# HGRN2 scan: query staging and prefix products, assembly of the intra-tile score matrix, and output accumulation

A Trainium2 kernel in Tile, reviewed for correctness before it was run.

## The reference

~~~python
import jax, jax.numpy as jnp
from jax import lax
import numpy as np
D_MODEL = 1024
BATCH = 1
SEQ = 128
DEPTH = 1
DEC_BATCH = 1
DEC_SEQ = 1024
PAST_LEN = 128
GRID_W = 64
MLA_HEADS = 8
Q_LORA = 384
KV_LORA = 256
QK_NOPE = 64
QK_ROPE = 32
V_DIM = 64
QK_SCALE = (QK_NOPE + QK_ROPE) ** -0.5
QBLK = 128
ROPE_BASE = 10000.0
HG_HEADS = 8
HG_DK = 64
HG_DV = 64
CHUNK = 16
D_FF = 2816
EPS = 1e-6
N_MOD = 9
MLA_W = MLA_HEADS * V_DIM
HG_KW = HG_HEADS * HG_DK
HG_W = HG_HEADS * HG_DV
IN_SPLITS = (Q_LORA, KV_LORA, QK_ROPE, HG_KW, HG_KW, HG_KW, HG_W, HG_W, D_MODEL, D_MODEL)
D_IN = Q_LORA + KV_LORA + QK_ROPE + 3 * HG_KW + 2 * HG_W + 2 * D_MODEL
kernel_name = "hybrid_mla_hgrn2_prefix_dit_step"
def rmsnorm(x, g):
    xf = x.astype(jnp.float32)
    xf = xf * lax.rsqrt(jnp.mean(xf * xf, axis=-1, keepdims=True) + EPS)
    return (xf * g.astype(jnp.float32)).astype(x.dtype)
def modulate(x, g, shift, scale):
    return rmsnorm(x, g) * (1.0 + scale) + shift
def swiglu(h, w1, w3, w2):
    return (jax.nn.silu(h @ w1) * (h @ w3)) @ w2
def axial_rope(x):
    T = x.shape[1]
    rows = T // GRID_W
    row = jnp.repeat(jnp.arange(rows), GRID_W).astype(jnp.float32)
    col = jnp.tile(jnp.arange(GRID_W), rows).astype(jnp.float32)
    half = QK_ROPE // 2
    quarter = half // 2
    inv = ROPE_BASE ** (-jnp.arange(quarter, dtype=jnp.float32) / quarter)
    shape = (1, T) + (1,) * (x.ndim - 3) + (quarter,)
    def rot(xa, pos):
        ang = pos[:, None] * inv
        c = jnp.cos(ang).reshape(shape).astype(x.dtype)
        s = jnp.sin(ang).reshape(shape).astype(x.dtype)
        x1, x2 = xa[..., :quarter], xa[..., quarter:]
        return jnp.concatenate([x1 * c - x2 * s, x2 * c + x1 * s], axis=-1)
    return jnp.concatenate([rot(x[..., :half], row), rot(x[..., half:], col)], axis=-1)
def mla_attention(q_nope, q_rope, k_nope, k_rope, v):
    B, Tq = q_nope.shape[:2]
    nb = Tq // QBLK
    def block(qs):
        qn, qr = qs
        s = jnp.einsum('bqhd,bkhd->bhqk', qn, k_nope) + jnp.einsum('bqhr,bkr->bhqk', qr, k_rope)
        p = jax.nn.softmax(s.astype(jnp.float32) * QK_SCALE, axis=-1).astype(v.dtype)
        return jnp.einsum('bhqk,bkhd->bqhd', p, v)
    qn = q_nope.reshape(B, nb, QBLK, MLA_HEADS, QK_NOPE).transpose(1, 0, 2, 3, 4)
    qr = q_rope.reshape(B, nb, QBLK, MLA_HEADS, QK_ROPE).transpose(1, 0, 2, 3, 4)
    o = lax.map(block, (qn, qr))
    return o.transpose(1, 0, 2, 3, 4).reshape(B, Tq, MLA_HEADS * V_DIM)
def hgrn2_chunked(q, k, logf, v, s0):
    B, T, H, DK = q.shape
    DV = v.shape[-1]
    n = T // CHUNK
    qc = q.reshape(B, n, CHUNK, H, DK)
    kc = k.reshape(B, n, CHUNK, H, DK)
    vc = v.reshape(B, n, CHUNK, H, DV)
    b = jnp.cumsum(logf.reshape(B, n, CHUNK, H, DK), axis=2)
    mask = jnp.tril(jnp.ones((CHUNK, CHUNK), dtype=bool))[:, :, None, None]
    diff = b[:, :, :, None] - b[:, :, None, :]
    decay = jnp.where(mask, jnp.exp(jnp.where(mask, diff, 0.0)), 0.0)
    A = jnp.einsum('bntshk,bnthk,bnshk->bnhts', decay, qc, kc)
    o_intra = jnp.einsum('bnhts,bnshv->bnthv', A, vc)
    g = b[:, :, -1]
    dS = jnp.einsum('bnshk,bnshv->bnhkv', kc * jnp.exp(g[:, :, None] - b), vc)
    def step(S, inp):
        gj, dSj = inp
        return jnp.exp(gj)[..., None] * S + dSj, S
    s_final, S_prev = lax.scan(step, s0.astype(jnp.float32),
                               (g.transpose(1, 0, 2, 3), dS.transpose(1, 0, 2, 3, 4)))
    S_prev = S_prev.transpose(1, 0, 2, 3, 4)
    o_inter = jnp.einsum('bnthk,bnhkv->bnthv', qc * jnp.exp(b), S_prev)
    return (o_intra + o_inter).reshape(B, T, H, DV), s_final
def token_mixer(h, cache, lb, w_in, q_norm_g, w_qb, kv_norm_g, w_kvb, w_up_attn, hg_norm_g, w_up_rec, w_out):
    B, T, _ = h.shape
    f32 = jnp.float32
    split_idx = [int(i) for i in np.cumsum(IN_SPLITS)[:-1]]
    qc, kvc, kr, hq, hf_f, hf_b, hi, hgate, ga, gr = jnp.split(h @ w_in, split_idx, axis=-1)
    q = (rmsnorm(qc, q_norm_g) @ w_qb).reshape(B, T, MLA_HEADS, QK_NOPE + QK_ROPE)
    q_nope, q_rope = q[..., :QK_NOPE], q[..., QK_NOPE:]
    ckv = rmsnorm(kvc, kv_norm_g)
    if cache is None:
        ckv_all, kr_all = ckv, kr
        s0 = jnp.zeros((B, 2, HG_HEADS, HG_DK, HG_DV), f32)
    else:
        cache_ckv, cache_kr, cache_state = cache
        q_rope = axial_rope(q_rope)
        ckv_all = jnp.concatenate([cache_ckv, ckv], axis=1)
        kr_all = jnp.concatenate([cache_kr, axial_rope(kr)], axis=1)
        s0 = cache_state.astype(f32)
    kv = (ckv_all @ w_kvb).reshape(B, ckv_all.shape[1], MLA_HEADS, QK_NOPE + V_DIM)
    o_attn = mla_attention(q_nope, q_rope, kv[..., :QK_NOPE], kr_all, kv[..., QK_NOPE:])
    heads = lambda t, d: t.reshape(B, T, HG_HEADS, d).astype(f32)
    flip = lambda t: jnp.flip(t, axis=1)
    q_h = jax.nn.silu(heads(hq, HG_DK))
    v_h = heads(hi, HG_DV)
    lb_h = lb.reshape(2, HG_HEADS, HG_DK)
    f_fw = lb_h[0] + (1.0 - lb_h[0]) * jax.nn.sigmoid(heads(hf_f, HG_DK))
    f_bw = lb_h[1] + (1.0 - lb_h[1]) * jax.nn.sigmoid(heads(hf_b, HG_DK))
    o_fw, s_fw = hgrn2_chunked(q_h, 1.0 - f_fw, jnp.log(f_fw), v_h, s0[:, 0])
    o_bw, s_bw = hgrn2_chunked(flip(q_h), flip(1.0 - f_bw), flip(jnp.log(f_bw)), flip(v_h), s0[:, 1])
    o_rec = rmsnorm(o_fw + flip(o_bw), hg_norm_g) * jax.nn.silu(heads(hgate, HG_DV))
    o_rec = o_rec.reshape(B, T, HG_W).astype(h.dtype)
    merged = jax.nn.sigmoid(ga) * (o_attn @ w_up_attn) + jax.nn.sigmoid(gr) * (o_rec @ w_up_rec)
    out = merged @ w_out
    if cache is None:
        return out, (ckv, kr, jnp.stack([s_fw, s_bw], axis=1).astype(h.dtype))
    return out, None
def trunk_layer(x, mod, cache, lb, norm_g, ffn1, ffn2, mixer_w):
    m = [mod[:, i][:, None, :] for i in range(N_MOD)]
    x = x + 0.5 * m[2] * swiglu(modulate(x, norm_g[0], m[0], m[1]), *ffn1)
    mix, ctx = token_mixer(modulate(x, norm_g[1], m[3], m[4]), cache, lb, *mixer_w)
    x = x + m[5] * mix
    x = x + 0.5 * m[8] * swiglu(modulate(x, norm_g[2], m[6], m[7]), *ffn2)
    return x, ctx
def setup_inputs(seed: int = 0) -> dict:
    key = jax.random.key(seed)
    ks = list(jax.random.split(key, 32))
    D = D_MODEL
    def nrm(shape, s=1.0):
        return s * jax.random.normal(ks.pop(), shape, jnp.float32)
    def gain(shape):
        return 1.0 + nrm(shape, 0.1)
    return {
        "x_prompt": nrm((BATCH, SEQ, D)),
        "x_sample": nrm((DEC_BATCH, DEC_SEQ, D)),
        "cache_ckv": nrm((DEC_BATCH, DEPTH, PAST_LEN, KV_LORA)),
        "cache_krope": nrm((DEC_BATCH, DEPTH, PAST_LEN, QK_ROPE)),
        "state_hgrn": nrm((DEC_BATCH, DEPTH, 2, HG_HEADS, HG_DK, HG_DV), 0.5),
        "c": nrm((DEC_BATCH, D)),
        "c_ctx": nrm((D,)),
        "w_ada": nrm((DEPTH, D, N_MOD * D), 0.5 * D ** -0.5),
        "b_ada": nrm((DEPTH, N_MOD * D), 0.01),
        "norm_g": gain((DEPTH, 3, D)),
        "ffn1_w1": nrm((DEPTH, D, D_FF), D ** -0.5),
        "ffn1_w3": nrm((DEPTH, D, D_FF), D ** -0.5),
        "ffn1_w2": nrm((DEPTH, D_FF, D), D_FF ** -0.5),
        "ffn2_w1": nrm((DEPTH, D, D_FF), D ** -0.5),
        "ffn2_w3": nrm((DEPTH, D, D_FF), D ** -0.5),
        "ffn2_w2": nrm((DEPTH, D_FF, D), D_FF ** -0.5),
        "w_in": nrm((DEPTH, D, D_IN), D ** -0.5),
        "q_norm_g": gain((DEPTH, Q_LORA)),
        "w_qb": nrm((DEPTH, Q_LORA, MLA_HEADS * (QK_NOPE + QK_ROPE)), Q_LORA ** -0.5),
        "kv_norm_g": gain((DEPTH, KV_LORA)),
        "w_kvb": nrm((DEPTH, KV_LORA, MLA_HEADS * (QK_NOPE + V_DIM)), KV_LORA ** -0.5),
        "w_up_attn": nrm((DEPTH, MLA_W, D), MLA_W ** -0.5),
        "hg_gamma": nrm((2, DEPTH + 1, HG_KW), 0.5),
        "hg_norm_g": gain((DEPTH, HG_DV)),
        "w_up_rec": nrm((DEPTH, HG_W, D), HG_W ** -0.5),
        "w_out": nrm((DEPTH, D, D), D ** -0.5),
        "final_g": gain((D,)),
    }
def reference(x_prompt, x_sample, cache_ckv, cache_krope, state_hgrn, c, c_ctx, w_ada, b_ada, norm_g,
              ffn1_w1, ffn1_w3, ffn1_w2, ffn2_w1, ffn2_w3, ffn2_w2, w_in, q_norm_g, w_qb, kv_norm_g, w_kvb,
              w_up_attn, hg_gamma, hg_norm_g, w_up_rec, w_out, final_g):
    lb_all = jnp.cumsum(jax.nn.softmax(hg_gamma.astype(jnp.float32), axis=1), axis=1)
    xp, xs = x_prompt, x_sample
    new_ckv, new_kr, new_st = [], [], []
    for l in range(DEPTH):
        mod_p = (jax.nn.silu(c_ctx) @ w_ada[l] + b_ada[l]).reshape(1, N_MOD, D_MODEL)
        mod_s = (jax.nn.silu(c) @ w_ada[l] + b_ada[l]).reshape(c.shape[0], N_MOD, D_MODEL)
        ffn1 = (ffn1_w1[l], ffn1_w3[l], ffn1_w2[l])
        ffn2 = (ffn2_w1[l], ffn2_w3[l], ffn2_w2[l])
        mixer_w = (w_in[l], q_norm_g[l], w_qb[l], kv_norm_g[l], w_kvb[l], w_up_attn[l],
                   hg_norm_g[l], w_up_rec[l], w_out[l])
        lb = lb_all[:, l]
        xp, (ckv, kr, st) = trunk_layer(xp, mod_p, None, lb, norm_g[l], ffn1, ffn2, mixer_w)
        new_ckv.append(ckv)
        new_kr.append(kr)
        new_st.append(st)
        xs, _ = trunk_layer(xs, mod_s, (cache_ckv[:, l], cache_krope[:, l], state_hgrn[:, l]), lb,
                            norm_g[l], ffn1, ffn2, mixer_w)
    y_prompt = rmsnorm(xp, final_g)
    y_sample = rmsnorm(xs, final_g)
    new_ckv_arr = jnp.stack(new_ckv, axis=1)
    new_kr_arr = jnp.stack(new_kr, axis=1)
    new_st_arr = jnp.stack(new_st, axis=1)
    return (y_prompt, y_sample, new_ckv_arr, new_kr_arr, new_st_arr)
_drawn_inputs = setup_inputs
def setup_inputs(seed=0):
    import zlib
    import numpy as np
    out = dict(_drawn_inputs(seed))
    spreads = {}
    factors = {'cache_ckv': 8.0,
     'cache_krope': 8.0,
     'state_hgrn': 8.0,
     'b_ada': 2.716,
     'q_norm_g': 8.0,
     'w_qb': 2.747,
     'hg_norm_g': 5.551}
    for name, (base, spread) in spreads.items():
        noise = np.random.default_rng([zlib.crc32(name.encode()), seed]).standard_normal(out[name].shape)
        drawn = base * np.exp(spread * noise) if base else spread * noise
        out[name] = __import__('jax').numpy.asarray(drawn.astype(out[name].dtype))
    for name, factor in factors.items():
        out[name] = (out[name] * factor).astype(out[name].dtype)
    return out
~~~

## The kernel before

This version passed the check below.

Parts that the change does not touch are left out, as marked.

~~~python
from contextlib import ExitStack
from functools import partial
from itertools import chain
import concourse.bass as bass
import concourse.tile as tile
from concourse import mybir
from concourse.bass import ts
F32 = mybir.dt.float32
F32R = mybir.dt.float32r
BF16 = mybir.dt.bfloat16
U8 = mybir.dt.uint8
I32 = mybir.dt.int32
AF = mybir.ActivationFunctionType
ALU = mybir.AluOpType
AX = mybir.AxisListType
PSUM = bass.MemoryType.PSUM
DRAM = bass.MemoryType.DRAM
P = 128
D = 1024
KT = D // P
TL = 1024
TC = 128
T = TL + TC
TW = T + 8
CW = 384
NCH = T // CW
FF = 2816
NF = FF // P
ORDER = (2, 0, 1)
H = 8
EPS = 1e-6
SIDE = (1, 2, 3, 4, 5, 6, 7, 8)
QKS = 96.0 ** -0.5
BK = 32
ROOT = float(0x5F3759DF)
NT = T // P
LB_MIN = 1e-8
QW = T // 4
QUARTERS = [(q * QW, (q + 1) * QW) for q in range(4)]
QS = 3, 0, 1, 2
UP = 4, 5, 6, 7, 0, 1, 2, 3
INTO = 3, 2, 0, 1
PAIRS = (3, 0), (1, 2)
PLAIN = 4, 3
PRODUCTS = (1, 6, 7, 5, 2, 4, 3)
HALF = 2 * QW
HF = NF // 2
SWEEP = (2, 1, 6, 7, 4, 5)
STEPS = len(SWEEP) * HF
CELLS = (0, 0, "st"), (1, 0, "up"), (2, 0, "up"), (0, 1, "ps1"), (1, 1, "dn"), (2, 1, "dn"), (3, 0, "up"), (3, 1, "dn")
CUT = 320
VISITS = {
# ... lines 53 to 62 left out
HEAD = 7
# ... lines 64 to 88 left out
class Trunk:
    def __init__(self, tc, a, o):
        self.tc, self.nc, self.a, self.o = tc, tc.nc, a, o
    def run(self):
        self.part, self.mode, self.chunks = {}, "ffn1", ORDER
        nc, tc, a = self.nc, self.tc, self.a
        with ExitStack() as st:
            self.cp = st.enter_context(tc.tile_pool(name="cp", bufs=1))
            self.wp = st.enter_context(tc.tile_pool(name="wp", bufs=1))
            self.tp = st.enter_context(tc.tile_pool(name="tp", bufs=25))
            self.dp = st.enter_context(tc.tile_pool(name="dp", bufs=1, space=DRAM))
            self.consts()
            self.xs = self.dp.tile([KT, P, T], F32, name="xs")
            self.modt = self.cp.tile([P, 9, KT, 2], F32, name="modt")
            self.gs = self.cp.tile([P, 3, KT, 2], F32, name="gs")
# ... lines 104 to 108 left out
            with tc.tile_pool(name="mp", bufs=1) as mp:
# ... lines 110 to 116 left out
    def start(self):
        nc, a, pp = self.nc, self.a, self.pp
        self.sc = self.cp.tile([P, KT, 32], F32, name="sc")
# ... lines 120 to 184 left out
        def tail():
# ... lines 186 to 189 left out
            for j in range(2):
                pb = pp.tile([P, 2], F32, tag="ps1", bufs=1, name="pb")
                for k in range(KT):
                    nc.tensor.matmul(pb, raw[j][:, k], self.modt[:, 0, k], start=k == 0, stop=k == KT - 1)
                bias = self.cp.tile([P, 2], F32, tag="bias", bufs=6, name="bias")
# ... lines 195 to 216 left out
    def ada_half(self, m, h):
# ... lines 218 to 225 left out
        ps = self.pp.tile([P, P], F32, tag="ps1", bufs=1, name="adap")
# ... lines 227 to 243 left out
        pt = self.pp.tile([P, P], F32, tag="ps1", bufs=1, name="adat")
# ... lines 245 to 256 left out
    def tt(self, dt, name):
        return self.tp.tile([P, TW], dt, tag="T", name=name)
    def consts(self):
        nc, cp, a = self.nc, self.cp, self.a
        self.cc = cp.tile([P, KT, 2], F32, name="cc")
        nc.sync.dma_start(self.cc, a["cc"])
        self.vec = cp.tile([P, 126], F32, name="vec")
        nc.sync.dma_start(self.vec, a["vecs"])
        self.ident = cp.tile([P, P], F32, name="ident")
        nc.sync.dma_start(self.ident, a["ident"])
        self.ones = cp.tile([P, P], F32, name="ones")
        nc.vector.memset(self.ones, 1.0 / D)
        self.onesb = cp.tile([P, 2], F32, name="onesb")
# ... lines 270 to 272 left out
        self.epst = cp.tile([P, 1], F32, name="epst")
# ... lines 274 to 281 left out
        mx = cp.tile([P, 8], F32, name="lbmx")
        e0 = cp.tile([P, 8], F32, name="lbe0")
        e1 = cp.tile([P, 8], F32, name="lbe1")
# ... lines 285 to 291 left out
        self.lb = cp.tile([P, 8], F32, name="lb")
        self.lb1 = cp.tile([P, 8], F32, name="lb1")
# ... lines 294 to 296 left out
    def ffn_pools(self, st):
# ... lines 298 to 300 left out
        self.fp = st.enter_context(tc.tile_pool(name="fp", bufs=1, reuse_waits="tile"))
        self.pp = st.enter_context(tc.tile_pool(name="pp", bufs=1, space=PSUM, reuse_waits="tile"))
    def hl(self, raw, shape, eng=None, pin=lambda i: i):
        wh = self.wp.tile(shape, F32R, tag="wh", bufs=3, name="wh")
        wl = self.wp.tile(shape, F32R, tag="wl", bufs=3, name="wl")
# ... lines 306 to 308 left out
    def load_in(self, i):
        return self.load_w(self.a["w_in"][i], KT, P, eng=self.nc.vector if i in (0, 2, 3) else None)
    def load_w(self, src, kt, m, pin=lambda i: i, eng=None):
        return self.hl(self.load_raw(src, kt, m), [P, kt, m], eng, pin)
    def load_raw(self, src, kt, m):
        raw = self.wp.tile([P, kt, m], F32, tag="raw", bufs=2, name="raw")
        self.nc.sync.dma_start(raw, src)
        return raw
    def ada_pe(self, m, buf):
        nc, a, pin = self.nc, self.a, self.tc.keep_in_program_order
        ws = []
        ps = self.pp.tile([P, 256], F32, tag="ps1", bufs=1, name="adap")
# ... lines 321 to 339 left out
        row = self.fp.tile([P, 256], F32, tag="hf", bufs=self.hfb, name="adar")
        nc.scalar.copy(row, ps)
        self.ada_put(m, row, "ps1")
    def ada_parts(self, ms):
# ... lines 344 to 346 left out
        def load(n):
            m, k = units[n]
            ws.clear()
            for v, tag in enumerate(("wl", "wh", "wl", "wh")):
                w = self.wp.tile([P, D], F32, tag=tag, bufs=3, name="wada")
                nc.sync.dma_start(w, a["w_ada"][(k + v) * P : (k + v + 1) * P, m * D : (m + 1) * D])
                ws.append(w)
        acc = self.fp.tile([P, 256], F32, name="adacc")
        for n, (m, k) in enumerate(units):
            load(n)
            yield
            ps = self.pp.tile([P, 256], F32, tag="tr", bufs=1, name="adap")
# ... lines 359 to 376 left out
    def ada_put(self, m, row, tag):
        nc = self.nc
        pt = self.pp.tile([P, 2, P], F32, tag=tag, bufs=1, name="adat")
# ... lines 380 to 388 left out
    def ada_sum(self, ms, cb, w2, small):
        nc, a = self.nc, self.a
        HD = D // 2
# ... lines 392 to 447 left out
    def rstd(self, r, ps, w=CW, out=None):
# ... lines 449 to 452 left out
        else:
            t = self.fp.tile([P, n], F32, tag="hf", bufs=self.hfb, name="rt")[:, :w]
# ... lines 455 to 460 left out
    def norm(self, c, i):
# ... lines 462 to 469 left out
        for k in range(KT):
            t = self.fp.tile([P, hi - lo], F32, tag=self.nt[0], bufs=self.nt[1], name="xn")
# ... lines 472 to 480 left out
    def stat_end(self, c, out=None):
# ... lines 482 to 484 left out
        ps = self.pp.tile([P, hi - lo], F32, tag=self.st[0], bufs=self.st[1], name="nps")
# ... lines 486 to 496 left out
    def finish(self, lo, hi):
        nc = self.nc
        r = self.rs[:, lo:hi]
        for k in range(KT):
# ... lines 501 to 506 left out
            nc.sync.dma_start(self.o["yT"][k][:, lo:hi], xv)
    def mm3(self, ps, terms, start=True, stop=True, pin=lambda i: i):
        nc = self.nc
        n = len(terms)
# ... lines 511 to 521 left out
    def dense_g(self, w, c, tag, bufs, m=P):
        wh, wl = w
        ps = self.pp.tile([m, CW], F32, tag=tag, bufs=bufs, name=tag)
# ... lines 525 to 534 left out
    def combos(self, w2, kt, n, new):
        nc, pin = self.nc, self.tc.keep_in_program_order
        wc = self.wc = self.dp.tile([4, kt, P, 512], F32, name="wc")
# ... lines 538 to 569 left out
    def w_pair(self, raws, p, src=None):
        nc = self.nc
        if src:
            t = raws[p] = self.wp.tile([P, 2, 512], F32, tag="raw", bufs=2, name="raw")
# ... lines 574 to 577 left out
        wh = self.wp.tile([P, 2, 512], F32R, tag="wh", bufs=3, name="wh")
        wl = self.wp.tile([P, 2, 512], F32R, tag="wl", bufs=3, name="wl")
# ... lines 580 to 582 left out
    def way_down(self, l, w2, gm, wsum):
        nc = self.nc
        A, B = slice(HALF, T), slice(0, HALF)
# ... lines 586 to 590 left out
        F = lambda v: v.bitcast(F32R)
# ... lines 592 to 651 left out
        def load_w3(j):
            if j < 8 or l:
                t = (self.tt if l else self.wide)(dt=F32, name="w3")
            else:
                t = self.wp.tile([P, 1024], F32, tag=("wh", "wl", "wh")[j - 8], bufs=3, name="w3")
# ... lines 657 to 736 left out
        for s in range(STEPS):
# ... lines 738 to 752 left out
            for m, r, _ in cells:
                if both:
                    mms(s - 1, m, r, False, False)
                mms(s, m, r, kk == 0 and i not in (6, 7, 4), kk == HF - 1)
                if kk == HF - 1:
                    self.taken(i, m, r, banks[m, r], gm)
        b0 = [self.bank(t, "down", cut) for t in ("st", "up", "up", "up")]
        def mm(ps, m, j, lo, hi):
            wh, wl = F(w3[j][:, ts(m, P)]), F(w3[j][:, 512 + m * P : 640 + m * P])
            xh, xl, o = (tails if lo and not l else last)[j]
            v = slice(lo - o, hi - o)
            self.mm3(ps, [(wh, wl, F(xh[:, v]), F(xl[:, v]))], start=j == 0, stop=j == HF - 1)
        if not l:
            self.xh, self.xl = [[hb[2 * k + v].bitcast(F32R) for k in range(KT)] for v in range(2)]
            self.st, self.rsp = ("dn", 3), "ps1"
            norms = [self.norm(c, 1) for c in ORDER]
            order = [6, 7, 8, 9, 10, 0, 1, 2, 3, 4, 5]
            self.tail = norms[2]
        for j in range(HEAD):
            for m in range(4):
                mm(b0[m], m, j, 0, cut)
            if j < 4:
                square(j + 4, 0, HALF)
# ... lines 776 to 788 left out
        for m in range(4):
            for j in range(HEAD, HF):
                mm(b0[m], m, j, 0, cut)
            if not l:
                for _ in range(2):
# ... lines 794 to 803 left out
        for m in range(4):
            for j in range(HF):
                mm(b1[m], m, j, cut, HALF)
                if m == 1 and j == (1 if l else 3):
                    if l:
# ... lines 809 to 829 left out
    def hf(self, name):
        return self.fp.tile([P, CW if self.mode == "ffn1" else QW], F32, tag="hf", bufs=3, name=name)
    def mixer_consts(self, cp):
        nc, a = self.nc, self.a
        self.mask = cp.tile([P, 6, BK], U8, name="mask")
        mf = self.tt(F32, "maskf")[:, : 6 * BK]
        nc.scalar.dma_start(mf, a["mask"])
        self.tc.keep_in_program_order(nc.vector.tensor_copy(self.mask.rearrange("p a b -> p (a b)"), mf))
    def mixer(self):
        nc, tc = self.nc, self.tc
        dram = lambda n, sh: self.dp.tile(sh, F32, name=n)
# ... lines 841 to 843 left out
        with ExitStack() as st:
            self.fp = st.enter_context(tc.tile_pool(name="hp", bufs=1, reuse_waits="tile"))
            self.pp = st.enter_context(tc.tile_pool(name="pp", bufs=1, space=PSUM, reuse_waits="tile"))
            self.st, self.nt, self.hfb = ("sm", 3), ("t", 3), 2
            self.hgrn()
        with ExitStack() as st:
            self.kp = self.fp = st.enter_context(tc.tile_pool(name="kp", bufs=1, reuse_waits="tile"))
            self.pp = st.enter_context(tc.tile_pool(name="pp", bufs=1, space=PSUM, reuse_waits="tile"))
            self.attn()
    def proj(self, w, c, m=P):
        return self.dense(w, c, "mm", self.mmb, m)
    def proj_g(self, w, c):
        return self.dense_g(w, c, "mm", self.mmb)
    def sigm(self, ps):
        s = self.fp.tile([P, CW], F32, tag="sg", bufs=3, name="sg")
        self.nc.scalar.activation(s, ps, AF.Sigmoid)
        return s
    def proj_f(self, i, h, out):
# ... lines 862 to 864 left out
        w = self.load_in(i)
        for c in ORDER:
            s = self.sigm((yield from self.proj_g(w, c)))
            lo, hi = c * CW, (c + 1) * CW
# ... lines 869 to 873 left out
    def proj_q(self, i, out):
        q = out["q"] = self.tt(F32, "q")
        w = self.load_in(i)
        for c in ORDER:
            ps = yield from self.proj_g(w, c)
            self.nc.vector.tensor_mul(q[:, c * CW : (c + 1) * CW], ps, self.sigm(ps))
            yield
    def proj_v(self, i, out):
        nc = self.nc
        V = out["V"] = self.tt(F32, "V")
        w = self.load_in(i)
        pend = []
        def turn():
            c, t = pend.pop(0)
            pt = self.pp.tile([P, CW], F32, tag="sm", bufs=3, name="vt")
            for j in range(3):
                nc.tensor.transpose(pt[:, ts(j, P)], t[:, ts(j, P)], self.ident)
            nc.scalar.copy(V[:, c * CW : (c + 1) * CW], pt)
        for c in ORDER:
            ps = yield from self.proj_g(w, c)
            t = self.fp.tile([P, CW], F32, tag="t", bufs=3, name="t")
# ... lines 895 to 901 left out
    def proj_gate(self, i, p, oT, out):
# ... lines 903 to 905 left out
        def post():
            c, s = pend.pop(0)
            cs = slice(c * CW, (c + 1) * CW)
            ps = self.pp.tile([P, 3, P], F32, tag="sm", bufs=3, name="rb")
            for j in range(3):
                for v in range(2):
                    rt = out["r"][:, 3 * c + j, v : v + 1].to_broadcast([P, 64])
                    o = slice(64 * v, 64 * v + 64)
                    nc.tensor.matmul(
                        ps[o, j], rt, self.ident, start=True, stop=True, tile_position=(0, 64 * v), skip_group_check=True
                    )
            ps = ps.rearrange("p a b -> p (a b)")
# ... lines 918 to 920 left out
        for c in ORDER:
            ps = yield from self.proj_g(w, c)
            s = self.sigm(ps)
            t = self.fp.tile([P, CW], F32, tag="t", bufs=3, name="t")
# ... lines 925 to 931 left out
    def proj_sg(self, j):
        w = self.load_in(20 + j)
        for c in ORDER:
            s = self.sigm((yield from self.proj_g(w, c)))
            self.nc.sync.dma_start(self.sg[j // KT, j % KT][:, c * CW : (c + 1) * CW], s)
            yield
    def hgrn(self):
        nc = self.nc
        self.mmb = 2
        for tag, n in (("lv", 3), ("sm", 3), ("mm", 2)):
            self.pp.tile([P, 512], F32, tag=tag, bufs=n, name=tag)
        f32 = lambda n, sh: self.fp.tile(sh, F32, name=n)
        A, B = slice(0, 64), slice(64, P)
        self.kr = {m: f32(f"kr{m}", [P, T]) for m in (32, 64)}
        self.XY = [f32(n, [P, 48, 8]) for n in "XY"]
        self.As = [f32(f"A{i}", [P, NT, BK]) for i in range(2)]
        heads = [{} for _ in range(H)]
        pairs = [{} for _ in range(4)]
# ... lines 950 to 956 left out
        f0, q0, v0 = feed(0)
        for i, g in enumerate([v0] * 4 + [q0] * 4 + [f0] * 4):
            next(g)
            if i > 1:
# ... lines 961 to 965 left out
        for t in self.XY:
            pin(nc.vector.memset(t[:, :, 3:4], 1.0))
        for t in [*self.kr.values(), *self.As]:
            pin(nc.gpsimd.memset(t, 0.0))
        def scan_of(h):
            d = heads[h]
            d["h"], d["pair"] = h, pairs[h // 2]
            d["Gall"] = self.fp.tile([P, 9], F32, tag="Gall", bufs=2, name="Gall")
# ... lines 974 to 1024 left out
    def tmp(self, n, bufs=1, sh=(P, CW)):
        return self.fp.tile(list(sh), F32, tag=n, bufs=bufs, name=n)
    def scan_pre(self, d):
        nc = self.nc
        fs, q, hh = d["f"], d["pair"]["q"], d["h"] % 2
        QP = d["QP"] = self.tt(F32, "QP")
        A, B = slice(0, 64), slice(64, P)
        X, Y = self.XY
        tmp = self.tmp
        Kf, Qf = d["Kb"], d["Qb"] = tmp("Kb", 1, (P, T)), tmp("Qb", 1, (P, T))
        TKf, Tmf = d["TK"], d["Tm"] = tmp("TK", 2, (P, T // 8)), tmp("T8", 2, (P, T // 8))
        flat = lambda t: t.rearrange("p n e -> p (n e)")
        e8 = lambda t: t.rearrange("p (n e) -> p n e", e=8)
        for b in ORDER:
            c0 = b * CW
            cs = slice(c0, c0 + CW)
            Kb, Qb = Kf[:, cs], Qf[:, cs]
            TK, Tm = TKf[:, ts(b, 48)], Tmf[:, ts(b, 48)]
            fv = e8(fs[:, cs])
            nc.scalar.activation(Kb[A], fs[A, cs], AF.Copy, scale=-1.0, bias=1.0)
            nc.scalar.activation(Kb[B], fs[B, c0 + 1 : c0 + CW + 1], AF.Copy, scale=-1.0, bias=1.0)
            for r in (A, B):
                nc.scalar.copy(Qb[r], q[64 * hh : 64 * hh + 64, cs])
            yield
            for out, pos, off, eng in ((X, (2, 1, 0), 1, nc.vector), (Y, (4, 5, 6, 7), 0, nc.gpsimd)):
                for n, o in enumerate(pos):
                    ov, iv = out[:, :, o : o + 1], fv[:, :, o + off : o + off + 1]
                    if n == 0:
                        nc.scalar.copy(ov, iv)
                    else:
                        eng.tensor_mul(ov, iv, out[:, :, pos[n - 1] : pos[n - 1] + 1])
            nc.vector.reciprocal(Y[:, :, 0:3], X[:, :, 0:3])
            yield
            nc.vector.reciprocal(X[:, :, 4:8], Y[:, :, 4:8])
            yield
            for r, x, y in ((A, X, Y), (B, Y, X)):
                nc.vector.tensor_mul(Kb[r], Kb[r], flat(x)[r])
                nc.vector.tensor_mul(Qb[r], Qb[r], flat(y)[r])
            TQ = tmp("TQ", 2, (P, 48))
            f8 = fs[:, c0 + 8 : c0 + 8 + CW - 7 : 8]
            nc.vector.tensor_copy(TK[A], Y[A, :, 7])
# ... lines 1066 to 1068 left out
            nc.vector.tensor_mul(Tm, TK, TQ)
            nc.gpsimd.tensor_tensor(e8(QP[:, cs]), e8(Qb), TQ.unsqueeze(2).to_broadcast([P, 48, 8]), ALU.mult)
            yield
    def scan_lev(self, d):
        nc = self.nc
        d.update(d["pair"])
        V, hh, Gall = d["V"], d["h"] % 2, d["Gall"]
        if not hh:
            d["o"] = d["pair"]["o"] = self.tt(F32, "oT")
        A, B = slice(0, 64), slice(64, P)
        tmp = self.tmp
        dS = d["dS"] = self.fp.tile([P, 9, 64], F32, tag="dS", bufs=1, name="dS")
        S = d["S"] = self.fp.tile([P, 8, 64], F32, tag="S", bufs=1, name="S")
        nc.sync.dma_start(S[A, 0], self.a["state"][d["h"], 0])
        nc.sync.dma_start(S[B, 7], self.a["state"][d["h"], 1])
        Kb, Qb, TK, Tm, qp = d["Kb"], d["Qb"], d["TK"], d["Tm"], d["QP"][:, :T]
        bc = lambda t, m: t.unsqueeze(2).to_broadcast([t.shape[0], t.shape[1], m])
        lv = lambda sh: self.pp.tile(sh, F32, tag="lv", bufs=3, name="lv")
        mb = lambda i: self.mask[:, i].unsqueeze(1).to_broadcast([P, NT, BK])
        blk = lambda j, g, n=BK: slice(j * P + g * n, j * P + g * n + n)
        hm = lambda t, m: t.rearrange("p (n h m) -> p n h m", h=2, m=m)
        KE = tmp("KE", 1, (P, T))
        def tiles(out, lhsT, rhs, row, col, start=True, stop=True):
            nc.tensor.matmul(
                out, lhsT, rhs, start=start, stop=stop, tile_position=(row, col), skip_group_check=True
            )
        def near(k, q, i):
            ps = lv([P, NT, BK]), lv([P, NT, BK])
            for j in range(NT):
                for g in range(4):
                    for r, t in zip((A, B), ps):
                        v = blk(j, g)
                        tiles(t[ts(g, BK), j], k[r, v], q[r, v], r.start, BK * g)
            for v in range(2):
                nc.vector.copy_predicated(self.As[v], mb(2 * i + v), ps[v])
        def scale(m):
            tv = Tm.rearrange("p (n h) -> p n h", h=2)
            tL, tR = tv[:, :, 0], tv[:, :, 1]
            Tn = Gall if m == 64 else tmp(f"T{2 * m}", 2, (P, T // (2 * m)))
            for r, eng, t, side, tt in (
                (A, nc.gpsimd, qp, 1, tL),
                (A, nc.vector, KE, 0, tR),
                (B, nc.vector, KE, 1, tL),
                (B, nc.vector, qp, 0, tR),
            ):
                v = hm(t, m)[r, :, side]
                eng.tensor_tensor(v, v, bc(tt[r], m), ALU.mult)
            nc.vector.tensor_mul(Tn, tL, tR)
            return Tn
# ... lines 1118 to 1122 left out
        nc.vector.tensor_tensor(e8(KE), e8(Kb), bc(TK, 8), ALU.mult)
        near(Kb, Qb, 0)
        yield
        near(KE, qp, 1)
# ... lines 1127 to 1131 left out
        yield
        full = [lv([P, 3, P]) for _ in range(NCH)]
        for m in (32, 64):
            for j in range(NT):
                for g in range(P // m):
                    out = full[j // 3][ts(g, m), j % 3, ts(g ^ 1, m)]
                    tiles(out, self.kr[m][:, blk(j, g, m)], qp[:, blk(j, g ^ 1, m)], 0, m * g)
            Tm = scale(m)
            if m < 64:
                key_half(64)
            yield
        Af = d["Af"] = tmp("Af", 1, (P, NT, P))
        kT = {}
        for b in ORDER:
            bs = slice(3 * b, 3 * b + 3)
            for i, t in enumerate(self.As):
                for g in range(4):
                    tiles(full[b][ts(g, BK), :, ts(g, BK)], self.ident[:, ts(g, BK)], t[:, bs], 0, BK * g, not i, bool(i))
            nc.scalar.copy(Af[:, bs], full[b])
        for b in ORDER:
            pt = self.pp.tile([P, 3, P], F32, tag="sm", bufs=3, name="kt")
            for j in range(3):
                nc.tensor.transpose(pt[:, j], KE[:, ts(3 * b + j, P)], self.ident)
            kT[b] = tmp("kT", 3, (P, 3, P))
            nc.scalar.copy(kT[b], pt)
        yield
        for b in ORDER:
            pd = self.pp.tile([P, 3, P], F32, tag="sm", bufs=3, name="dS")
            for j in range(3):
                nc.tensor.matmul(pd[:, j], kT[b][:, j], V[:, ts(3 * b + j, P)], start=True, stop=True)
            nc.scalar.copy(dS[:, 3 * b : 3 * b + 3], pd[:, :, 64 * hh : 64 * hh + 64])
        yield
    def scan_out(self, d):
        nc = self.nc
        h, V, QP, Gall, S, dS = d["h"], d["V"], d["QP"], d["Gall"], d["S"], d["dS"]
        A, B = slice(0, 64), slice(64, P)
        nc.sync.dma_start(self.o["st"][h], dS[:, 8])
# ... lines 1169 to 1171 left out
        yield
        off = 64 * (h % 2)
        r = slice(off, off + 64)
        for b in ORDER:
            po = self.pp.tile([P, 3, P], F32, tag="sm", bufs=3, name="po")
            for j in range(3):
                t = 3 * b + j
                nc.tensor.matmul(
                    po[r, j], V[:, t * P + off : t * P + off + 64], d["Af"][:, t], start=True, stop=(t == 8)
                )
                if t < 8:
                    nc.tensor.matmul(po[r, j], S[:, t], QP[:, ts(t, P)], start=False, stop=True)
            nc.scalar.copy(d["o"][r, b * CW : (b + 1) * CW], po[r].rearrange("p a b -> p (a b)"))
            yield
    def rec_norm(self, oT, out):
        nc = self.nc
        pin = self.tc.keep_in_program_order
# ... lines 1189 to 1191 left out
        ps = self.pp.tile([P, NT, 2], F32, tag="sm", bufs=3, name="ops")
        for j in range(NT):
            nc.tensor.matmul(ps[:, j], sq[:, ts(j, P)], self.onesb, start=True, stop=True)
        r, t, v = [self.fp.tile([P, NT, 2], F32, tag="rn", bufs=6, name="rn") for _ in range(3)]
        nc.vector.tensor_scalar(v, ps, EPS, None, ALU.add)
# ... lines 1197 to 1205 left out
    def attn(self):
# ... lines 1207 to 1209 left out
        f32 = lambda n, sh, dt=F32: self.fp.tile(sh, dt, name=n)
        self.lnexp()
        for tag, n in (("mx", 2), ("av", 2), ("tr", 1)):
            self.pp.tile([P, 512], F32, tag=tag, bufs=n, name=tag)
# ... lines 1214 to 1216 left out
        with tc.tile_pool(name="np", bufs=1, reuse_waits="tile") as self.fp:
            onesq, onesk = f32("onesq", [P, P]), f32("onesk", [P, P])
            nc.vector.memset(onesq, 1.0 / 384)
            nc.vector.memset(onesk, 1.0 / 256)
            rope = self.tt(F32, "rope")[:, :TL]
            nc.sync.dma_start(rope, a["rope"])
            krf = self.fp.tile([96, 2, P], F32, name="krf")
            cst = self.fp.tile([P, T], F32, tag="nt", bufs=2, name="cst")[:, : 2 * P]
# ... lines 1225 to 1229 left out
            nc.sync.dma_start(krf[R, 0], a["krT"])
            nc.vector.tensor_copy(krs[0][R, TL:T], krf[R, 0])
            nc.vector.tensor_sub(krs[1][R, TL:T], krf[R, 0], krs[0][R, TL:T])
            for i in range(2):
                nc.scalar.copy(ck[i][0][:, TL:T], cst[:, i])
                nc.gpsimd.tensor_sub(ck[i][1][:, TL:T], cst[:, i], ck[i][0][:, TL:T])
            def put_k(i, c, t):
                for lo, hi, g in segs(c):
# ... lines 1238 to 1261 left out
            KT_ = [(self.tt(F32R, f"kth{i}"), self.tt(F32R, f"ktl{i}")) for i in range(4)]
            for i in range(4):
                for v in range(2):
                    (nc.vector.tensor_copy if (i + v) % 2 else nc.scalar.copy)(KT_[i][v][R1, :T], krs[v][R1])
            for _ in self.keys(0, ck, ckc, KT_[0:2], ktc[0:2], kv[0], ("mm", 3)):
                pass
            next(prev, None)
        with tc.tile_pool(name="ap", bufs=1, reuse_waits="tile") as self.fp:
            self.heads(qn, ck, ckc, KT_, ktc, rope, kv[1])
    def heads(self, qn, ck, ckc, KT_, ktc, rope, w0):
        nc = self.nc
        Q = [(self.tt(F32R, f"qh{i}"), self.tt(F32R, f"ql{i}")) for i in range(2)]
# ... lines 1274 to 1284 left out
        ctx = lambda h: self.head_ctx(h, qc[h], ktc[h % 4], vc[h // 2])
        mm = "mm", 3
        q0, q1 = [self.queries(h, qn, rope, Q[h], qc, mm) for h in range(2)]
        v0 = self.values(0, ck, ckc, Vs[0], vc, w0)
        for _ in weave([v0, q0]):
            pass
        for _, ql in Q:
            nc.gpsimd.memset(ql[96:97, :TL].bitcast(F32), 0.0)
        for t in Vs[0] + Vs[1]:
            nc.gpsimd.memset(t[:, :, 1].bitcast(F32), 1.0)
            nc.gpsimd.memset(t[:, :, 4].bitcast(F32), 0.0)
        ada = self.ada_parts((5, 6, 7))
        next(ada)
        for n, _ in enumerate(weave([rowmax(0, 0), q1])):
            if n == 5:
                next(ada)
        self.pend, self.mo = [], [None] * 8
        pre = self.preload()
        for h in range(H):
# ... lines 1304 to 1311 left out
            for j in range(2):
                rm = rowmax(h, 1) if not j else iter(()) if last else rowmax(h + 1, 0)
                sd = weave(side[j])
                for t, _ in enumerate(self.block(h, j, Q[h % 2], kset(h), vset(h))):
                    next(rm, None)
                    if t in SIDE:
# ... lines 1318 to 1328 left out
    def normed(self, i0, n, ones, gain, put):
        nc = self.nc
        ws = [self.load_w(self.a["w_in"][i0 + i], KT, P) for i in range(n)]
        def unit(c):
            tt = self.fp.tile([P, T], F32, tag="nt", bufs=2, name="nt")
            sq = self.fp.tile([P, 2, CW], F32, tag="nsq", bufs=2, name="nsq")
            for i in range(n):
                t = tt[:, ts(i, CW)]
                ps = self.proj(ws[i], c)
                nc.vector.tensor_copy(t, ps)
# ... lines 1339 to 1342 left out
            ps = self.pp.tile([P, CW], F32, tag="mx", bufs=2, name="nps")
            nc.tensor.matmul(ps, ones, sq[:, 0], start=True, stop=True)
            r = sq[:, 1]
            self.rstd(r, ps)
            for i in range(n):
                t = tt[:, ts(i, CW)]
                nc.vector.scalar_tensor_tensor(t, t, gain[:, i : i + 1], r, ALU.mult, ALU.mult)
                put(i, c, t)
            yield
        return [unit(c) for c in ORDER]
    def rope_key(self, rope, krs, krf, ktc):
        nc = self.nc
        A, R = slice(0, 64), slice(64, 96)
        w = self.load_w(self.a["w_kr"], KT, 64)
        def unit(c):
            t = self.fp.tile([64, CW], F32, tag="krt", bufs=1, name="krt")
            nc.vector.tensor_copy(t, self.proj(w, c, 64))
            for lo, hi, g in segs(c):
# ... lines 1361 to 1366 left out
                u = self.kp.tile([P, 2, CW], F32, tag="u", bufs=2, name="u")[R, :, : hi - lo]
# ... lines 1368 to 1372 left out
            yield
        return [unit(c) for c in ORDER]
    def preload(self):
        nc = self.nc
        for k in (4, 5, 6, 7, 0, 1, 2):
            th, tl = self.mo[k] = self.tt(F32R, "oh"), self.tt(F32R, "ol")
            src = self.oat[k] if k < 4 else self.orec[k - 4]
            for c in range(NCH):
                cs = slice(c * CW, (c + 1) * CW)
                raw = self.fp.tile([P, CW], F32, tag="vt", bufs=2, name="oraw")
# ... lines 1383 to 1386 left out
    def put_oat(self, h, r, cs, ob):
        nc = self.nc
        if h < 6:
            nc.sync.dma_start(self.oat[h // 2][r, cs], ob)
            return
        if self.mo[3] is None:
            self.mo[3] = self.tt(F32R, "oh"), self.tt(F32R, "ol")
        th, tl = self.mo[3]
        nc.scalar.copy(th[r, cs], ob)
        nc.gpsimd.tensor_sub(tl[r, cs], ob, th[r, cs])
    def load_kv(self, src):
        raw = self.wp.tile([P, 2, P], F32, tag="raw", bufs=2, name="raw")
        self.nc.sync.dma_start(raw, src)
        return raw, *self.hl(raw, [P, 2, P])
    def load_kv0(self):
        nc, a = self.nc, self.a
        kv = "p (v k m) -> p v k m"
        raw = self.wp.tile([P, 512], F32, tag="raw", bufs=2, name="rkv").rearrange(kv, v=2, k=2)
        for v, n in enumerate(("w_kn", "w_v")):
            nc.sync.dma_start(raw[:, v], a[n][0])
        t = self.wp.tile([P, 1024], F32R, tag="raw", bufs=2, name="wkv")
        wh, wl = [t[:, ts(i, 512)].rearrange(kv, v=2, k=2) for i in range(2)]
        nc.scalar.copy(wh, raw)
        nc.gpsimd.tensor_sub(wl, raw, wh)
        return [(raw[:, v], wh[:, v], wl[:, v]) for v in range(2)]
    def values(self, p, ck, ckc, V, vc, w=None, tag=("mx", 2)):
        nc = self.nc
        raw, wh, wl = w or self.load_kv(self.a["w_v"][p])
        Vc = self.fp.tile([P, P], F32, tag="vc", bufs=2, name="vc")
        ps = self.pp.tile([P, P], F32, tag=tag[0], bufs=tag[1], name="vps")
# ... lines 1417 to 1420 left out
        for c in range(NCH):
            cs = slice(c * CW, (c + 1) * CW)
            ps = self.pp.tile([P, CW], F32, tag=tag[0], bufs=tag[1], name="vps")
            self.mm3(ps, [(wh[:, i], wl[:, i], ck[i][0][:, cs], ck[i][1][:, cs]) for i in range(2)])
            vt = self.fp.tile([P, CW], F32, tag="vt", bufs=2, name="vt")
            nc.scalar.copy(vt, ps)
            yield
            pt = self.pp.tile([P, CW], F32, tag=tag[0], bufs=tag[1], name="vpt")
            for i in range(3):
                nc.tensor.transpose(pt[:, ts(i, P)], vt[:, ts(i, P)], self.ident)
            pv = pt.rearrange("p (t a d) -> p t a d", t=3, a=2)
            nc.scalar.copy(V[c][:, :, 0:3:2], pv)
            nc.vector.tensor_sub(V[c][:, :, 3:6:2], pv, V[c][:, :, 0:3:2])
            yield
    def keys(self, p, ck, ckc, KT_, ktc, w=None, tag=("mx", 2)):
        nc = self.nc
        raw, wh, wl = w or self.load_kv(self.a["w_kn"][p])
        A = slice(0, 64)
        for c in range(NCH):
            cs = slice(c * CW, (c + 1) * CW)
            ps = self.pp.tile([P, CW], F32, tag=tag[0], bufs=tag[1], name="kps")
# ... lines 1442 to 1447 left out
        ps = self.pp.tile([P, P], F32, tag=tag[0], bufs=tag[1], name="kps")
# ... lines 1449 to 1453 left out
    def queries(self, h, qn, rope, q, qcs, tag=("mx", 2)):
        nc = self.nc
        A, R = slice(0, 64), slice(64, 96)
        w = self.load_w(self.a["w_qb"][h], 3, P)
        qc = self.fp.tile([96, P], F32, tag="qc", bufs=2, name="qc")
# ... lines 1459 to 1465 left out
        for c in ORDER:
            cs = slice(c * CW, (c + 1) * CW)
            ps = self.pp.tile([P, CW], F32, tag=tag[0], bufs=tag[1], name="qps")
            self.mm3(ps, [(w[0][:, i], w[1][:, i], qn[i][0][:, cs], qn[i][1][:, cs]) for i in range(3)])
            for lo, hi, g in segs(c):
# ... lines 1471 to 1476 left out
                u = self.kp.tile([P, 2, CW], F32, tag="u", bufs=2, name="u")[:, :, : hi - lo]
# ... lines 1478 to 1486 left out
    def rowmax(self, q, kt, j):
        nc = self.nc
        mx = self.fp.tile([P, 4, 3], F32, tag="mx3", bufs=2, name="mx3")
        for qi in range(4):
            qs = ts(4 * j + qi, P)
            for c in range(NCH):
                ps = self.pp.tile([P, CW], F32, tag="mx", bufs=2, name="mps")
                nc.tensor.matmul(ps, q[0][0:96, qs], kt[0][0:96, ts(c, CW)], start=True, stop=True)
                nc.vector.tensor_reduce(mx[:, qi, c : c + 1], ps, AX.X, ALU.max)
            yield
        m4 = self.fp.tile([P, 4], F32, tag="m4", bufs=2, name="m4")
        nc.vector.tensor_reduce(m4, mx, AX.X, ALU.max)
        pt = self.pp.tile([1, 512], F32, tag="tr", bufs=1, name="mtr")
        for qi in range(4):
            nc.tensor.transpose(pt[:, ts(qi, P)], m4[:, qi : qi + 1], self.ident)
        nc.scalar.activation(q[0][96:97, ts(j, 512)], pt, AF.Copy, scale=-1.0)
        yield
    def av(self):
        nc = self.nc
        h, j, t, po, V, eh, el = self.pend.pop(0)
        o = h % 2
        v = V[t // 3][:, t % 3].rearrange("p a d -> p (a d)")
        wh, wl = v[:, 64 * o : 64 * o + P], v[:, 192 + 64 * o : 192 + 64 * o + P]
        nc.tensor.matmul(po, wh, eh, start=(t == 0), stop=False)
        nc.tensor.matmul(po, wl, eh, start=False, stop=False)
        nc.tensor.matmul(po, wh, el, start=False, stop=(t == 8))
        if t < 8:
            return
        A, B = (slice(0, 64), slice(64, P)) if o == 0 else (slice(64, P), slice(0, 64))
        ob = self.fp.tile([P, 512], F32, tag="ob", bufs=1, name="ob")
        r = self.fp.tile([P, 512], F32, tag="rc", bufs=1, name="rc")
        nc.scalar.activation(r[A], po[B], AF.Ln)
        nc.scalar.activation(r[A], r[A], AF.Exp, scale=-1.0)
        nc.vector.scalar_tensor_tensor(ob[A], po[B], -1.0, r[A], ALU.mult, ALU.mult)
        nc.vector.tensor_mul(r[A], po[A], r[A])
        nc.vector.scalar_tensor_tensor(ob[A], ob[A], 2.0, r[A], ALU.add, ALU.mult)
        self.put_oat(h, A, ts(j, 512), ob[A])
    def block(self, h, j, q, kt, V):
        nc = self.nc
        qh, ql = q
        R = slice(0, 97)
        qs = ts(j, 512)
        po = self.pp.tile([P, 512], F32, tag="av", bufs=2, name="po")
        for t in range(9):
            ks = ts(t, P)
            ps = self.pp.tile([P, 512], F32, tag="mm", bufs=self.mmb, name="sps")
            nc.tensor.matmul(ps, kt[0][R, ks], qh[R, qs], start=True, stop=False)
            nc.tensor.matmul(ps, kt[1][R, ks], qh[R, qs], start=False, stop=False)
            nc.tensor.matmul(ps, kt[0][R, ks], ql[R, qs], start=False, stop=True)
            e = self.fp.tile([P, 512], F32, tag="e", bufs=2, name="e")
            nc.scalar.activation(e, ps, AF.Exp, scale=QKS)
            ehl = self.fp.tile([P, 1024], F32R, tag="ehl", bufs=4, name="ehl")
            eh, el = ehl[:, 0:512], ehl[:, 512:1024]
            nc.scalar.copy(eh, e)
            eng = nc.vector if t % 3 == 2 or (h == H - 1 and j and t % 2) else nc.gpsimd
            eng.tensor_sub(el, e, eh)
            self.pend.append((h, j, t, po, V, eh, el))
# ... lines 1544 to 1546 left out
    def head_ctx(self, h, qc, ktc, Vc):
        nc = self.nc
        r = slice(64 * (h % 2), 64 * (h % 2) + 64)
        ps = self.pp.tile([P, P], F32, tag="tr", bufs=1, name="sps")
        nc.tensor.matmul(ps, qc, ktc, start=True, stop=True)
        sm = lambda t: self.fp.tile([P, 1], F32, tag=t, bufs=1, name=t)
        nm, sums = sm("nm"), sm("sums")
        Pt = self.fp.tile([P, P], F32, tag="pc", bufs=1, name="pc")
# ... lines 1555 to 1559 left out
        pt = self.pp.tile([P, P], F32, tag="tr", bufs=1, name="ptc")
# ... lines 1561 to 1563 left out
        po = self.pp.tile([64, P], F32, tag="tr", bufs=1, name="poc")
# ... lines 1565 to 1568 left out
    def half(self, name, dt=F32):
        return self.fp.tile([P, 2 * QW], dt, tag="xp", bufs=6, name=name)
    def wide(self, name, dt=F32):
        return self.fp.tile([P, T], dt, tag="hh", bufs=8, name=name)
    def slim(self, name):
        return self.fp.tile([P, QW], F32, tag="sl", bufs=4, name=name)
    def bank(self, tag, name, n=QW):
        return self.pp.tile([P, n], F32, tag=tag, bufs=3 if tag in ("up", "dn") else 1, name=name)
    def merge(self):
        nc, a, pin = self.nc, self.a, self.tc.keep_in_program_order
        hl, wo = self.mo, a["w_out"]
        A, B = slice(HALF, T), slice(0, HALF)
# ... lines 1581 to 1706 left out
        self.hd = self.dp.tile([2, 4, P, 4, QW], F32, name="hd1")
# ... lines 1708 to 1780 left out
        self.tail = tail()
    def new_b(self, q, wide=False):
        def new(n):
            w = QW + (2 if q == QS[0] else 0)
# ... lines 1785 to 1787 left out
    def alloc_b(self, l):
        self.B = [[self.new_b(q) for _ in range(2)] for q in range(4)]
        self.hd = self.dp.tile([2, 4, P, 4, QW], F32, name=f"hd{l}")
# ... lines 1791 to 1813 left out
    def sums(self, l):
        nc = self.nc
        self.X = [{}, {}]
        for r, (q0, q1) in enumerate(PAIRS):
            X = self.X[r]
# ... lines 1819 to 1831 left out
        for n, (r, k) in enumerate(steps):
            X = self.X[r]
            B = [v[:, j * QW : (j + 1) * QW] for v in t for j in range(2)]
            s = [self.half("hd") for _ in range(2)]
            S = [v[:, j * QW : (j + 1) * QW] for v in s for j in range(2)]
# ... lines 1837 to 1852 left out
    def plain_block(self, l, f, ws, after):
# ... lines 1854 to 1872 left out
        for j, q in order:
# ... lines 1874 to 1876 left out
            else:
# ... lines 1878 to 1886 left out
                if n > QW:
                    bias[j] = self.cp.tile([P, 2], F32, tag="bias", bufs=6, name="bias")
# ... lines 1889 to 1907 left out
    def fast_ops(self, l, fs):
        nc = self.nc
        raws, n = [None, None], 0
        def load(f, i):
            t = raws[i] = self.wp.tile([P, 2, 512], F32, tag="raw", bufs=2, name="raw")
# ... lines 1913 to 1918 left out
        for j, f in enumerate(fs):
# ... lines 1920 to 1927 left out
            for i in PRODUCTS:
# ... lines 1929 to 1932 left out
                t = self.wp.tile([P, 2, 512], F32R, tag=("wh", "wl")[n % 2], bufs=3, name="wo")
# ... lines 1934 to 1979 left out
    def ffn_fast(self, l, gm):
# ... lines 1981 to 1983 left out
        self.hs = self.dp.tile([NF, P, T], F32, name=f"hs{l}")
# ... lines 1985 to 2124 left out
_OUTS = {
# ... lines 2126 to 2130 left out
def kernel(**inputs):
# ... lines 2132 to 2136 left out
    a = {
        n: nc.dram_tensor(f"in_{n}", v.shape, mybir.dt.from_np(v.dtype), kind="ExternalInput").ap()
        for n, v in arrays.items()
    }
    o = {n: nc.dram_tensor(f"out_{n}", s, F32, kind="ExternalOutput").ap() for n, s in _OUTS.items()}
# ... lines 2142 to 2155 left out
~~~

## The change

The change lightens ScalarE and TensorE in the HGRN2 scan. Only the query half that must change partitions is still copied, and the first element of each prefix product is copied on the engine that continues the product. The 32×32 diagonal score blocks are added into `Af` by VectorE instead of passing through PSUM by identity matmuls. The outputs of eight tiles are packed into one full PSUM bank, even tiles on the low 64 partitions and odd tiles on the high 64, so that two wide copies and one small one evacuate a head.

~~~diff
--- before.py
+++ after.py
@@ -1042,25 +1042,26 @@
             TK, Tm = TKf[:, ts(b, 48)], Tmf[:, ts(b, 48)]
             fv = e8(fs[:, cs])
             nc.scalar.activation(Kb[A], fs[A, cs], AF.Copy, scale=-1.0, bias=1.0)
             nc.scalar.activation(Kb[B], fs[B, c0 + 1 : c0 + CW + 1], AF.Copy, scale=-1.0, bias=1.0)
-            for r in (A, B):
-                nc.scalar.copy(Qb[r], q[64 * hh : 64 * hh + 64, cs])
+            qv = q[64 * hh : 64 * hh + 64, cs]
+            far = B if hh == 0 else A
+            nc.scalar.copy(Qb[far], qv)
             yield
             for out, pos, off, eng in ((X, (2, 1, 0), 1, nc.vector), (Y, (4, 5, 6, 7), 0, nc.gpsimd)):
                 for n, o in enumerate(pos):
                     ov, iv = out[:, :, o : o + 1], fv[:, :, o + off : o + off + 1]
                     if n == 0:
-                        nc.scalar.copy(ov, iv)
+                        eng.tensor_copy(ov, iv)
                     else:
                         eng.tensor_mul(ov, iv, out[:, :, pos[n - 1] : pos[n - 1] + 1])
             nc.vector.reciprocal(Y[:, :, 0:3], X[:, :, 0:3])
             yield
             nc.vector.reciprocal(X[:, :, 4:8], Y[:, :, 4:8])
             yield
             for r, x, y in ((A, X, Y), (B, Y, X)):
                 nc.vector.tensor_mul(Kb[r], Kb[r], flat(x)[r])
-                nc.vector.tensor_mul(Qb[r], Qb[r], flat(y)[r])
+                nc.vector.tensor_mul(Qb[r], Qb[r] if r is far else qv, flat(y)[r])
             TQ = tmp("TQ", 2, (P, 48))
             f8 = fs[:, c0 + 8 : c0 + 8 + CW - 7 : 8]
             nc.vector.tensor_copy(TK[A], Y[A, :, 7])
             nc.vector.tensor_copy(TK[B], X[B, :, 0])
@@ -1142,13 +1143,12 @@
             yield
         Af = d["Af"] = tmp("Af", 1, (P, NT, P))
         kT = {}
         for b in ORDER:
-            bs = slice(3 * b, 3 * b + 3)
-            for i, t in enumerate(self.As):
-                for g in range(4):
-                    tiles(full[b][ts(g, BK), :, ts(g, BK)], self.ident[:, ts(g, BK)], t[:, bs], 0, BK * g, not i, bool(i))
-            nc.scalar.copy(Af[:, bs], full[b])
+            nc.scalar.copy(Af[:, 3 * b : 3 * b + 3], full[b])
+        for g in range(4):
+            r = slice(BK * g, BK * g + BK)
+            nc.vector.tensor_add(Af[r, :, r], self.As[0][r], self.As[1][r])
         for b in ORDER:
             pt = self.pp.tile([P, 3, P], F32, tag="sm", bufs=3, name="kt")
             for j in range(3):
                 nc.tensor.transpose(pt[:, j], KE[:, ts(3 * b + j, P)], self.ident)
@@ -1171,19 +1171,31 @@
                 nc.vector.scalar_tensor_tensor(S[r, s1], S[r, s0], Gall[r, g : g + 1], dS[r, g], ALU.mult, ALU.add)
         yield
         off = 64 * (h % 2)
         r = slice(off, off + 64)
-        for b in ORDER:
-            po = self.pp.tile([P, 3, P], F32, tag="sm", bufs=3, name="po")
-            for j in range(3):
-                t = 3 * b + j
-                nc.tensor.matmul(
-                    po[r, j], V[:, t * P + off : t * P + off + 64], d["Af"][:, t], start=True, stop=(t == 8)
-                )
-                if t < 8:
-                    nc.tensor.matmul(po[r, j], S[:, t], QP[:, ts(t, P)], start=False, stop=True)
-            nc.scalar.copy(d["o"][r, b * CW : (b + 1) * CW], po[r].rearrange("p a b -> p (a b)"))
-            yield
+        o, Af = d["o"][r], d["Af"]
+        ov = o[:, :TL].rearrange("p (s v n) -> p v s n", v=2, n=P)
+        def mm(out, lhsT, rhs, v, start, stop):
+            nc.tensor.matmul(
+                out, lhsT, rhs, start=start, stop=stop, tile_position=(0, 64 * v), skip_group_check=True
+            )
+        vt = lambda t: V[:, t * P + off : t * P + off + 64]
+        po = self.pp.tile([P, 4, P], F32, tag="sm", bufs=3, name="po")
+        for s in range(4):
+            t = 2 * s
+            for v, u in ((0, A), (1, B)):
+                mm(po[u, s], vt(t + v), Af[:, t + v], v, True, False)
+            for v, u in ((0, A), (1, B)):
+                mm(po[u, s], S[:, t + v], QP[:, ts(t + v, P)], v, False, True)
+            if s == 1:
+                yield
+        for v, u in ((0, A), (1, B)):
+            nc.scalar.copy(ov[:, v], po[u])
+        yield
+        pc = self.pp.tile([64, P], F32, tag="sm", bufs=3, name="po")
+        nc.tensor.matmul(pc, vt(8), Af[:, 8], start=True, stop=True)
+        nc.scalar.copy(o[:, TL:T], pc)
+        yield
     def rec_norm(self, oT, out):
         nc = self.nc
         pin = self.tc.keep_in_program_order
         sq = self.tt(F32, "osq")[:, :T]
~~~

## The check

The check is the build for the chip, then a run in the instruction-level simulator with its race detector on. The run must end, and the outputs must be finite and agree with the reference within bounds. The ways it can end:

A. it passes
B. a data race: two accesses to the same memory (SBUF, PSUM or DRAM) that nothing orders, a PSUM bank conflict among them
C. a semaphore race: a wait that different increments can meet, or an increment or clear that is not ordered with a wait and can change what the wait sees
D. deadlock or hang: instructions wait on each other for ever, whether the build finds the cycle, the simulator stops, or the run times out
E. NaN or inf turns up in an output or on the way
F. wrong values: finite, but they differ from the reference by more than the check allows
G. a read of memory that was never written or still holds another tile's data, or an access out of bounds
H. the build refuses the kernel: no space, an operand or instruction that the hardware rules do not allow, or a check of the builder such as low-precision accumulation
I. the chip stops the program with an error

## The review, before the run

**Score assembly, `full` to `Af` (riskiest).** `full = [lv([P, 3, P]) for _ in range(NCH)]` takes three PSUM tiles. Their only remaining writers are the matmuls into `full[j // 3][ts(g, m), j % 3, ts(g ^ 1, m)]`.
- With m=32 these cover (row block, column block) (0,1), (1,0), (2,3), (3,2).
- With m=64 they cover the two off-diagonal 64×64 blocks.
- The four 32×32 diagonal blocks of every 128×128 tile are left over: 4·32·32 = 4096 of 16384 elements, a quarter of the tile.

The removed identity matmuls wrote exactly those blocks (`full[b][ts(g, BK), :, ts(g, BK)]`). The new `nc.scalar.copy(Af[:, 3 * b : 3 * b + 3], full[b])` still reads all 128 partitions by 384 columns, so it reads the unwritten diagonal.

What lies in those bytes: tag `lv` has three slots, and `near` takes two `[P, NT, BK]` tiles per call from the same tag. Each `near` tile fills columns 0..287 on all partitions. The diagonals for j%3 = 0 and 1, and block 0 for j%3 = 2, therefore hold a released `near` tile's scores. The other three blocks of j%3 = 2 lie in columns 288..383, beyond any `near` tile.

`start=True` does not initialise them. The Trainium skill's PSUM page says such a matmul clears the has_written bits of the bank and quadrant and leaves unwritten data in place.

The later `tensor_add(Af[r, :, r], ...)` replaces every diagonal block, so final values would be right. The offending read has already been executed by then, and the simulator refuses a read of bytes that belong to an earlier tile. The first scanned head already reaches this, with b=2 first in `ORDER`. No visible line between the allocation and the copy clears the tile.

**Diagonal add.** `Af[r, :, r]` and `As[i][r]` are both [32, 9, 32] at the same start partition. The sum equals the old identity-matmul accumulation. ScalarE copy then VectorE overwrite is a tracked write-after-write on `Af`. Safe.

**Query staging.** For hh=0, `qv` is on partitions 0..63 and `far` is B; for hh=1, `qv` is on 64..127 and `far` is A. The near product reads `qv` and `flat(y)[r]` from the same start partition. `r is far` compares the same slice objects the loop uses. All of `Qb` is written. Safe.

**Prefix products.** `eng.tensor_copy(ov, iv)` is VectorE for X and GpSimd for Y, all SBUF. The indices are unchanged, and the dependency on the next `tensor_mul` is tracked. Safe.

**Output bank.** `po` is [P, 4, P] fp32, 512 columns, exactly one 2 KiB bank.
- Tile t=2s+v goes to partitions 64v..64v+63 with `tile_position=(0, 64 * v)`.
- The v=0 start clears quadrants 0–1 and the v=1 start clears quadrants 2–3, so interleaving the two groups does not drop a partial sum.
- The next s starts only after both groups finish, and same-bank writes within a tile keep their order.
- `S[:, t + v]` reaches index 7 of 8.

All of `po` is written before `po[u]` is copied. `ov` maps (s, v) to column (2s+v)·128. The copy from po[B] to another partition half is on ScalarE, as in the old query copy. Safe.

**Tile 8.** `pc` is [64, P] and fully written, with start and stop in one matmul. It goes to `o[:, TL:T]`, 128 columns. Safe.

**Slots and trips.** `scan_out` still yields four times after the state update, and `scan_lev` yields as before. `po` stays live across one yield and holds one of three `sm` slots; the other visible `sm` users allocate and drain without yielding. No slot cycle is visible. `Af` is still last read after the third yield.

**Numerics.** The add replaces an identity matmul, so the values do not get worse.

Least trust: the full-width ScalarE copy out of `full[b]`.

A 13%, B 2%, C 1%, D 2%, E 7%, F 2%, G 70%, H 2%, I 1%

Forecast: G

## The result

The version read memory that it had not written, or went out of bounds.

~~~text
RuntimeError: Attempt to read data for psum tensor lv_10568 (id: 255) accessed memory that's potentially conflicting with
  - rsp_9129 (line 1588, 
~~~

## The repair

A later version passed the same check. Against the failing version:

~~~diff
--- before.py
+++ after.py
@@ -1125,35 +1125,37 @@
         near(Kb, Qb, 0)
         yield
         near(KE, qp, 1)
         Tm = scale(8)
         yield
         near(KE, qp, 2)
         Tm = scale(16)
         key_half(32)
         yield
+        both = tmp("AB", 1, (P, NT, BK))
+        nc.vector.tensor_add(both, *self.As)
         full = [lv([P, 3, P]) for _ in range(NCH)]
         for m in (32, 64):
             for j in range(NT):
                 for g in range(P // m):
                     out = full[j // 3][ts(g, m), j % 3, ts(g ^ 1, m)]
                     tiles(out, self.kr[m][:, blk(j, g, m)], qp[:, blk(j, g ^ 1, m)], 0, m * g)
             Tm = scale(m)
             if m < 64:
                 key_half(64)
             yield
         Af = d["Af"] = tmp("Af", 1, (P, NT, P))
         kT = {}
         for b in ORDER:
-            nc.scalar.copy(Af[:, 3 * b : 3 * b + 3], full[b])
-        for g in range(4):
-            r = slice(BK * g, BK * g + BK)
-            nc.vector.tensor_add(Af[r, :, r], self.As[0][r], self.As[1][r])
+            bs = slice(3 * b, 3 * b + 3)
+            for g in range(4):
+                tiles(full[b][ts(g, BK), :, ts(g, BK)], self.ident[:, ts(g, BK)], both[:, bs], 0, BK * g)
+            nc.scalar.copy(Af[:, bs], full[b])
         for b in ORDER:
             pt = self.pp.tile([P, 3, P], F32, tag="sm", bufs=3, name="kt")
             for j in range(3):
                 nc.tensor.transpose(pt[:, j], KE[:, ts(3 * b + j, P)], self.ident)
             kT[b] = tmp("kT", 3, (P, 3, P))
             nc.scalar.copy(kT[b], pt)
         yield
         for b in ORDER:
             pd = self.pp.tile([P, 3, P], F32, tag="sm", bufs=3, name="dS")
~~~

## Which parts matter

Each of these was run through the same check:

- only the part of the repair at lines 1134 to 1134 (from `full = [lv([P, 3, P]) for _ in range(NCH)]`) of the failing version: read memory that it had not written, or went out of bounds, as before

## Why

The fault is in `scan_lev`, where this copy and this add stand in place of the identity matmuls; the copy makes the refused read:

`nc.scalar.copy(Af[:, 3 * b : 3 * b + 3], full[b])`
`nc.vector.tensor_add(Af[r, :, r], self.As[0][r], self.As[1][r])`

The copy reads all 128 partitions and all 384 columns of `full[b]`. The only matmuls left that write `full` go to `full[j // 3][ts(g, m), j % 3, ts(g ^ 1, m)]`. With m=32 they fill block (row, column) pairs (0,1), (1,0), (2,3), (3,2). With m=64 they fill the two off-diagonal 64×64 blocks.

The four 32×32 diagonal blocks of every 128×128 tile receive nothing. That is 4·32·32 = 4096 of 16384 elements. The change removed the only matmuls that wrote them.

`full` takes its three tiles from tag `lv`, whose PSUM served other tiles before. The unwritten bytes still belong to those tiles, so the ScalarE copy is refused. The message fits: a read for psum tensor `lv_10568` touches memory in conflict with an earlier tile, `rsp_9129`.

The message gives line 1588. If that counts in the failing file, the three hunks shift it by +1, −1 and +12, so it is line 1576 of the version before. Counting from the marker "lines 1565 to 1568 left out", that is the `return self.pp.tile(...)` line of `bank`. `rsp` would then be a tile made through `bank`.

The `near` tiles, `lv([P, NT, BK])`, cover columns 0..287. The diagonal blocks of `j % 3 = 2` for g = 1, 2, 3 lie in columns 288..383, which no `near` tile reaches. That is one way an older owner can survive there.

The later add overwrites every diagonal block in `Af`. The final values do not depend on the stale bytes, but the read has already happened.

The curing line of the repair writes the diagonal blocks before the copy: `tiles(full[b][ts(g, BK), :, ts(g, BK)], self.ident[:, ts(g, BK)], both[:, bs], 0, BK * g)`. Together with the off-diagonal matmuls it covers the whole tile, so the copy reads only written data. This removes the read of unwritten bytes and does not merely quiet the check.

`nc.vector.tensor_add(both, *self.As)` only supplies the operand. It lets one matmul per block replace the former accumulating pair: 12 identity matmuls per head against 24. Inserting only the lines before `full = ...` was run and failed as before, because nothing in that part writes `full`. The second part alone cannot work, since it needs `both` (not run). Removing the patch into `Af` is a consequence: the copy now carries the right diagonal.

The query staging, the prefix copies and the packed output banks have nothing to do with the fault. The repair leaves them alone and the repaired version passed.

The evidence does not settle which `b` or which columns raised the error. The width of `rsp` and the line that calls `bank` for it are not shown. The message is cut after its first entry, so `near` tiles may or may not also be listed.

## On a chip

Probably harmless on a chip in this kernel (not run there). The Trainium skill's PSUM page says that bytes a matmul does not write keep their old data and stay readable by ScalarE, so the copy would bring stale values into `Af`; by the code, the tracked `tensor_add` replaces them before any matmul uses `Af`. Without that overwrite, the same read would give wrong scores with no error.

## The review in hindsight

The review named the cause and the letter. The deciding step was to list which blocks of `full` the remaining matmuls write, find "4·32·32 = 4096 of 16384 elements" left over, and see that the copy still spans the whole tile.

Two further steps held up. It refused to count `start=True` as initialisation, and it refused to let the later `tensor_add` excuse a read that had already been executed.

One small gap remains. It named an owner, a released `near` tile, only for the bytes in columns 0..287. Of columns 288..383 it said only that they lie "beyond any `near` tile". The message names `rsp_9129`, a tile of another kind. The lines that create `rsp` are left out, so its exact owner could not be read. The review could still have noted that a new PSUM pool reuses banks of the earlier phase. The forecast did not depend on it.

The query staging, prefix copies, output bank and tile 8, which it closed as safe, agree with the repaired version, which keeps them and passes.

## What to carry to other kernels

When a change removes some of the writers of a tile, list the regions the remaining writers cover and compare them with every read, especially a wide copy kept from before. A later overwrite of the destination does not make the earlier read of the source legal in the simulator. A matmul's start flag clears status bits over the bank and the quadrants it writes but leaves the data outside the matmul's own output as it was, so unwritten PSUM still holds what earlier tiles left there.
